# A change to a kernel

A Trainium2 kernel in raw Bass. Each change is traced through the code before it is run; then its result is given, and at the end why.

## The inputs

From the reference program:

~~~python
D_MODEL = 1024
BATCH = 1
SEQ = 256
DEPTH = 1
HEAD_DIM = 64
N_HEADS = D_MODEL // HEAD_DIM
MOBA_HEADS = N_HEADS // 2
DIL_HEADS = N_HEADS - MOBA_HEADS
MOBA_WIDTH = MOBA_HEADS * HEAD_DIM
DIL_WIDTH = DIL_HEADS * HEAD_DIM
MIX_WIDTH = MOBA_WIDTH + DIL_WIDTH
IN_WIDTH = 3 * MIX_WIDTH
MOBA_BLOCK = 256
MOBA_TOPK = 3
MOBA_Q_CHUNK = 32
DIL_PAIRS = ((128, 1), (512, 4), (2048, 16))
DIL_BLOCK = 128
REL_BUCKETS = 32
REL_MAX_EXACT = 16
REL_MAX_DIST = 2048
PEER_HEADS = 8
PEER_N_KEYS = 128
PEER_N_EXPERTS = PEER_N_KEYS * PEER_N_KEYS
PEER_TOPK = 16
PEER_DK = 128
PEER_CHUNK = 128
DEEPNORM_ALPHA = (2 * DEPTH) ** 0.25
DEEPNORM_BETA = (8 * DEPTH) ** -0.25
LN_EPS = 1e-5
NEG_INF = -1e30
kernel_name = "hybrid_moba_dilated_peer_block"
_drawn_inputs = setup_inputs
def setup_inputs(seed: int = 0) -> dict:
    key = jax.random.key(seed)
    ks = jax.random.split(key, 17)
    f32 = jnp.float32
    def nrm(k, shape, s):
        return jax.random.normal(k, shape, f32) * s
    beta = DEEPNORM_BETA
    col_scale = jnp.concatenate([
        jnp.ones((2 * MOBA_WIDTH,), f32), jnp.full((MOBA_WIDTH,), beta, f32),
        jnp.ones((2 * DIL_WIDTH,), f32), jnp.full((DIL_WIDTH,), beta, f32)])
    return {
        "x": nrm(ks[0], (BATCH, SEQ, D_MODEL), 1.0),
        "c": nrm(ks[1], (BATCH, D_MODEL), 1.0),
        "w_ada": nrm(ks[2], (DEPTH, D_MODEL, 6 * D_MODEL), 0.2 * D_MODEL ** -0.5),
        "b_ada": nrm(ks[3], (DEPTH, 6 * D_MODEL), 0.01),
        "w_in": nrm(ks[4], (DEPTH, D_MODEL, IN_WIDTH), D_MODEL ** -0.5) * col_scale,
        "rel_bias": nrm(ks[5], (N_HEADS, REL_BUCKETS), 0.2),
        "gn_moba": 1.0 + nrm(ks[6], (DEPTH, MOBA_WIDTH), 0.02),
        "gn_dil": 1.0 + nrm(ks[7], (DEPTH, DIL_WIDTH), 0.02),
        "w_out": nrm(ks[8], (DEPTH, MIX_WIDTH, D_MODEL), beta * MIX_WIDTH ** -0.5),
        "ln1_g": 1.0 + nrm(ks[9], (DEPTH, D_MODEL), 0.02),
        "ln1_b": nrm(ks[10], (DEPTH, D_MODEL), 0.02),
        "w_q_peer": nrm(ks[11], (DEPTH, D_MODEL, PEER_HEADS * PEER_DK), D_MODEL ** -0.5),
        "sub_keys": nrm(ks[12], (DEPTH, 2, PEER_N_KEYS, PEER_DK // 2), (PEER_DK // 2) ** -0.5),
        "peer_u": nrm(ks[13], (DEPTH, PEER_N_EXPERTS, D_MODEL), beta * D_MODEL ** -0.5),
        "peer_v": nrm(ks[14], (DEPTH, PEER_N_EXPERTS, D_MODEL), beta),
        "ln2_g": 1.0 + nrm(ks[15], (DEPTH, D_MODEL), 0.02),
        "ln2_b": nrm(ks[16], (DEPTH, D_MODEL), 0.02),
    }
def setup_inputs(seed=0):
    import zlib
    import numpy as np
    out = dict(_drawn_inputs(seed))
    spreads = {}
    factors = {'gn_moba': 11.416, 'gn_dil': 12.071, 'ln2_g': 8.351, 'ln2_b': 8.225}
    for name, (base, spread) in spreads.items():
        noise = np.random.default_rng([zlib.crc32(name.encode()), seed]).standard_normal(out[name].shape)
        drawn = base * np.exp(spread * noise) if base else spread * noise
        out[name] = __import__('jax').numpy.asarray(drawn.astype(out[name].dtype))
    for name, factor in factors.items():
        out[name] = (out[name] * factor).astype(out[name].dtype)
    return out
~~~

## The kernel

This version passes the check below. Parts that the changes do not touch are left out, as marked.

~~~python
import math
from contextlib import ExitStack
import numpy as np
import concourse.bass as bass
from concourse import mybir
F32 = mybir.dt.float32
I32 = mybir.dt.int32
U32 = mybir.dt.uint32
ALU = mybir.AluOpType
ACT = mybir.ActivationFunctionType
AX = mybir.AxisListType
P = 128
D = 1024
T = 256
NT = T // P
KC = D // P
HD = 64
NH = 16
CH = 512
BUCKETS = 32
ROW = 384
MASKED = -1e30
ALPHA = 2.0 ** 0.25
EPS = 1e-5
SCALE = HD ** -0.5
PH = 8
NK = 128
TOPK = 16
SLOTS = PH * TOPK
PAIR = 2 * TOPK
TURNS = SLOTS // PAIR
RING = 8
WRING = 4
TAKEN = -3e38
DIAGS = 4
PIECES = 12
EXP_PIECE = 7
READ_HIGH, READ_LOW, READ_ALL = 3, 4, 5
STREAM = [("ada", 0), ("in", 0), ("in", 1), ("ada", 1), ("in", 3), ("ada", 2), ("ada", 3), ("ada", 4), ("in", 2), ("ada", 5),
          ("ada", 6), ("in", 4), ("ada", 7), ("ada", 8), ("in", 5), ("ada", 9), ("out", 0), ("out", 1), ("q", 0),
          ("ada", 10), ("ada", 11), ("q", 1)]
QUARTERS = 4
LN_PLACE, H_PLACE = 4, 5
W_PLACES = [0, LN_PLACE, H_PLACE, 1, 0, 2, 3, 1, 2, 3, 1, LN_PLACE, H_PLACE, 3, 0, H_PLACE, 1, LN_PLACE, 3]
W_ROUND = [W_PLACES[:n].count(place) for n, place in enumerate(W_PLACES)]
W_FIRST = [-1, 2, 2, 0, 0, 0]
NARROW = [0, 1, 6, 7, 4, 5]
WIDE = [2, 3] + NARROW
WIDE_FROM = 42
G1, SH2, SC2, G2 = range(4)
UNITS = [(0, 0, 0, 0), (0, 0, 1, 0), (0, 1, 0, 0), (0, 1, 1, 0), (1, 1, 0, 0), (1, 1, 0, 1), (1, 1, 1, 0), (1, 1, 1, 1),
         (1, 0, 0, 0), (1, 0, 0, 1), (1, 0, 1, 0), (1, 0, 1, 1)]
FIRST = (0, 1)
AFTER_HEAD0 = [("madd", 7), ("piece", 1, 0), ("gelu",)]
PIECED = (0, 3)
PLAN = (
    [("qkz", c, i) for c in range(3) for i in range(2)] + [("wsum", 0), ("bias",), ("warm", 3), ("modc", 0)]
    + [step for h in range(2) for step in (
        ("wsum", h + 1), ("qkh", h, 0, 0), ("qkh", h, 0, 1), ("qkh", h, 1, 0), ("qkh", h, 1, 1), ("qkh", h, 2, 0), ("modc", h + 1), ("qkh", h, 2, 1))]
    + [("wsum", 3), ("qkh", 2, 0, 0), ("qkh", 2, 0, 1), ("qkh", 2, 1, 0), ("qkh", 2, 1, 1), ("qkh", 2, 2, 0), ("modc", 3), ("qkh", 2, 2, 1),
       ("qk", 0, 0), ("qk", 0, 1), ("qk", 1, 0), ("qk", 1, 1),
       ("wsum", 4), ("S", 0), ("S", 1), ("v", 0, 0), ("wsum", 5), ("qk", 2, 0), ("qk", 2, 1), ("Tr", 0), ("Tr", 1), ("PV", 0), ("PV", 1), ("modrow", 0), ("madd", 0),
       ("yT", 0, 0), ("wsum", 6), ("qk", 3, 0), ("modrow", 1), ("madd", 1), ("wsum", 7),
       ("qk", 3, 1), ("modrow", 2), ("madd", 2), ("wsum", 8), ("S", 2), ("S", 3), ("modrow", 3), ("madd", 3), ("wsum", 9), ("v", 1, 0),
       ("modrow", 4), ("madd", 4), ("Tr", 2), ("Tr", 3), ("wsuma", 11), ("wo", 0, 0, 0), ("PV", 2), ("PV", 3), ("ny", 0), ("modrow", 5), ("madd", 5),
       ("yT", 0, 1), ("wo", 0, 0, 1), ("wsuma", 10, 0), ("xa", 0), ("wsuma", 10, 1), ("wo", 0, 1, 0), ("rows2",), ("wo", 0, 1, 1), ("ln1a", 0),
       ("va", 1, 1), ("ln1b", 0), ("hT", 0, 0), ("hT", 0, 1), ("wsumb", 10), ("wsumb", 11), ("q", 0, 0),
       ("s", 0, 0, 0), ("s", 0, 0, 1), ("v", 1, 1), ("modrow", 6), ("madd", 6), ("modrow", 7)]
    + [("piece", 0, 0), ("early",), ("q", 0, 1)] + [("piece", 0, j) for j in range(1, EXP_PIECE)] + [("v", 0, 1)]
    + [("piece", 0, j) for j in range(EXP_PIECE, PIECES)] + AFTER_HEAD0
)
HEAD1 = [(1,), (2, 3), (4,), (5, 6), (7,), (8,), (9, 10), (11,)]
LAG = 2
NARROW_LAG, NARROW_TO = 1, 12
VA_STEPS = 6
BY_DVE = [20, 22, 35, 36, 37] + [i for i in range(48, 112) if i % 16 in (2, 4, 5)]
FOLD = 114
BESIDE = {
    0: [("vcopy", 0, 1), ("S", 4), ("S", 5), ("Tr", 4)], 2: [("PV", 4), ("Tr", 5)], 3: [("s", 0, 1, 0), ("s", 0, 1, 1)], 5: [("PV", 5)],
    6: [("S", 6), ("S", 7)], 8: [("Tr", 6), ("Tr", 7)], 12: [("PV", 6)], 15: [("PV", 7), ("S", 8)], 17: [("S", 9)], 19: [("yT", 1, 1), ("Tr", 8)],
    20: [("Tr", 9)], 23: [("PV", 8)], 25: [("PV", 9), ("S", 10), ("S", 11)], 27: [("q", 0, 2)], 28: [("Tr", 10)], 29: [("s", 0, 2, 0)], 32: [("Tr", 11)],
    34: [("PV", 10), ("s", 0, 2, 1)], 36: [("PV", 11)], 37: [("ny", 1), ("yT", 1, 0)], 38: [("wo", 1, 1, 0), ("wo", 1, 0, 0)],
    40: [("wo", 1, 1, 1), ("wo", 1, 0, 1), ("xa", 1)], 44: [("ln1a", 1)], 47: [("ln1b", 1)], 50: [("hT", 1, 0), ("hT", 1, 1)], 52: [("q", 1, 2)],
    56: [("q", 0, 3)], 60: [("q", 1, 3)], 66: [("s", 0, 3, 0)], 68: [("q", 1, 0)], 70: [("s", 0, 3, 1)], 76: [("q", 1, 1)], 116: [("x1", 0)], 119: [("x1", 1)],
} | {84 + 2 * i + z: [("s", 1, i, z)] for i in range(4) for z in range(2)} | {96 + 2 * j: [("lnb", j // 2, j % 2)] for j in range(8)}
def gather_steps(i):
    turn, s = divmod(i, TOPK)
    out = [("dot", i)]
    if i < len(HEAD1):
        out += [("piece", 1, j) for j in HEAD1[i]]
    head, j = divmod(i - TOPK // 2, TOPK)
    if head >= 0 and head + 2 < NT * PH and j < PIECES:
        out += [("piece", head + 2, j)]
    out += BESIDE.get(i, [])
    if i >= SLOTS:
# ... lines 96 to 102 left out
CHUNK = {key: n for n, key in enumerate(STREAM)}
STEP_BANKS = 6
NO_FILL = ("early", "vcopy", "qkz", "qkh", "warm", "wsumb", "gelu", "ny", "xa", "rows2", "ln1a", "ln1b", "x1", "piece", "madd", "wsum", "wsuma", "dot", "slot", "fold", "ln2a", "ln2b", "ln2c")
OPENED = [("qk",) + s[1:] for s in PLAN if s[0] == "qkz"]
BEGUN = {("va",) + s[1:]: s for s in PLAN if s[0] == "v" and ("va",) + s[1:] in PLAN}
FILLS = OPENED + [BEGUN.get(s, s) for s in PLAN if s[0] not in NO_FILL and s not in OPENED and s not in BEGUN.values()]
APART = [("bias",)] + [("modc", h) for h in range(QUARTERS)] + [("wo", 0, 1, n) for n in range(2)]
PLACE = {s: (n % STEP_BANKS, n // STEP_BANKS) for n, s in enumerate(s for s in FILLS if s not in APART)}
PLACE |= {s: (STEP_BANKS + n % 2, n // 2) for n, s in enumerate(APART)}
RING_AT = [(NARROW[i % len(NARROW)] if i < WIDE_FROM else WIDE[(i - WIDE_FROM) % RING]) for i in range(NT * SLOTS)]
RING_ROUND = [RING_AT[:i].count(r) for i, r in enumerate(RING_AT)]
RING_BEFORE = [max((j for j in range(i) if RING_AT[j] == r), default=None) for i, r in enumerate(RING_AT)]
ENDING = range(NT * SLOTS - 2, NT * SLOTS)
PE_SLOTS = [i for i in range(NT * SLOTS) if i not in BY_DVE]
def unit_heads(u):
    t, g, par, half = UNITS[u]
    b0, n = (0, 4) if t == 0 else (2 * half, 2)
    return b0, n, 8 * g + 4 * par + b0
class Steps:
    def __init__(self, eng, sem):
        self.eng, self.sem, self.n = eng, sem, 0
    def then(self, ins):
        ins.then_inc(self.sem, 1)
        self.n = self.n + 1
    def settle(self):
        self.eng.wait_ge(self.sem, self.n)
def build(nc, A, out):
    ctx = ExitStack()
    with ctx:
        def sb(name, shape, dt=F32):
            return ctx.enter_context(nc.sbuf_tensor(name, shape, dt))
        def sem(name):
            return ctx.enter_context(nc.semaphore(name))
# ... lines 136 to 141 left out
        hT = hT_yT[:].rearrange("p (t k c) -> p k t c", t=NT, k=KC)
        x = sb("x", [P, NT, D])
        QT_h2T = sb("QT_h2T", [P, KC * T])
        QT = QT_h2T[:].rearrange("p (t b c) -> p b t c", t=NT, b=KC)
        h2T = [part.rearrange("p (k c) -> p k c", k=KC) for part in (xT_y[:, 0:D], QT_h2T[:, D:2 * D])]
        KT_qT = sb("KT_qT", [P, KC * T])
        KT = KT_qT[:].rearrange("p (b t) -> p b t", b=KC)
# ... lines 149 to 154 left out
        yT = [part.rearrange("p (k c) -> p k c", k=KC) for part in (h2_0[:], hT_yT[:, D:2 * D])]
# ... lines 156 to 186 left out
        gn = sb("gn", [P, KC])
        skT = sb("skT", [P, NK])
# ... lines 189 to 215 left out
        bank = [ctx.enter_context(nc.psum_tensor(f"bank{i}", [P, CH], F32))[:] for i in range(8)]
# ... lines 217 to 219 left out
        c_in, badac_in, bias_in, consts_in, x_in, rows_in, ln1_in, gnsk_in = (sem(n) for n in (
            "c_in", "badac_in", "bias_in", "consts_in", "x_in", "rows_in", "ln1_in", "gnsk_in"))
# ... lines 222 to 228 left out
        patch_read = sem("patch_read")
# ... lines 230 to 245 left out
        def tile_sum(t):
            return (bank[STEP_BANKS:], bank[:2])[t]
        def spent(eng, i):
            if i in BY_DVE:
                eng.wait_ge(dve_slot_done, BY_DVE.index(i) + 1)
            else:
                eng.wait_ge(slot_done, PE_SLOTS.index(i) + 1)
        def filled(eng, step):
            b, n = PLACE[step]
            eng.wait_ge(bank_full[b], n + 1)
            return bank[b]
        def freed(step):
            return bank_free[PLACE[step][0]]
        def settle_bank(eng, step):
            b, n = PLACE[step]
            eng.wait_ge(bank_free[b], n + 1)
        def arrived(eng, n, z):
            eng.wait_ge(w_in[W_PLACES[n]][z], 16 * (W_ROUND[n] + W_FIRST[W_PLACES[n]]))
        def chunk(eng, key):
            n = CHUNK[key]
            arrived(eng, n, 0)
            arrived(eng, n, 1)
            return places[W_PLACES[n]]
        def query_weights(eng, t, i):
            if t == 0 and i < 2:
                return lambda k, w=chunk(eng, ("q", 0)): w[:, k, :]
            part = "low" if i < 2 else "high"
            eng.wait_ge(wq_in[part], 16 * len(parts[part]))
            w = [tile.rearrange("p (k n) -> p k n", n=CH) for tile in parts[part]]
            return lambda k: w[min(k // 2, 2)][:, k - 2 * min(k // 2, 2), :]
        def scores(t, h, n):
            tile, at = (H_s[:, 2 * D:4 * D], h) if t else ((H_s[:, 0:D], T_h2[:, D:2 * D])[h // 4], h % 4)
            return tile.rearrange("p (h z n) -> p h z n", z=2, n=NK)[:, at:at + n]
        def query_T(t, i):
            return qT_first[i] if t == 0 and i < 2 else qT[:, t, 2 * i:2 * i + 2]
        def summed(eng, c):
            eng.wait_ge(acc_ready, c + 1)
        block = ctx.enter_context(nc.Block())
        @block.sync
        def _(sp):
            sp.dma_start(cin[:], A["c"]).then_inc(c_in, 16)
            def load(key, halves=(0, 1)):
                n = CHUNK[key]
                src = A["w"][n].rearrange("p (k n) -> p k n", k=KC)
                for z in halves:
                    half = slice(KC // 2 * z, KC // 2 * (z + 1))
                    sp.dma_start(places[W_PLACES[n]][:, half], src[:, half]).then_inc(w_in[W_PLACES[n]][z], 16)
            def load_modulation(h):
                dst = places[W_PLACES[CHUNK[("ada", h)]]]
                pieces = range(0, KC, 2 if h in PIECED else KC // 2)
                for k in pieces:
                    rows = slice(k, k + pieces.step)
                    done = piece_in[h, k // 2] if h in PIECED else w_in[W_PLACES[CHUNK[("ada", h)]]][k // 4]
                    for part in range(2):
                        src = A["w"][CHUNK[("ada", 2 * part + h // 2)]].rearrange("p (k n) -> p k n", k=KC)
                        here, there = slice(T * part, T * part + T), slice(T * (h % 2), T * (h % 2) + T)
                        sp.dma_start(dst[:, rows, here], src[:, rows, there]).then_inc(done, 16)
            def load_quarter(c, h):
                n = CHUNK[("in", (0, 1, 3)[c])]
                rows = slice(2 * h, 2 * h + 2)
                src = A["w"][n].rearrange("p (k n) -> p k n", k=KC)
                sp.dma_start(places[W_PLACES[n]][:, rows], src[:, rows]).then_inc(quarter_in[c][h], 16)
            def load_bias(g):
                shifts = bass.AP(A["scratch"].tensor, 1 + NH // 2 * g * ROW, [[1, P], [ROW, NH // 2], [1, T]])
                sp.dma_start(toep[:, NH // 2 * g:NH // 2 * (g + 1)], shifts).then_inc(hankel_in[g], 16)
# ... lines 311 to 338 left out
            summed(sp, 4)
            load(("ada", 6))
            filled(sp, ("qk", 0, 1))
            load(("in", 4))
            filled(sp, ("qk", 1, 1))
            load(("ada", 7))
            load_bias(1)
            summed(sp, 5)
            load(("ada", 8))
            filled(sp, ("qk", 2, 1))
            load(("in", 5))
            def load_patch(c, i):
                src = A["w"][CHUNK[("ada", c)]].rearrange("p (k n) -> p k n", k=KC)
                n = patch_of[c].index((i, 0))
                sp.dma_start(patches[c][i], src[:, n:n + patches[c][i].shape[1]]).then_inc(patch_in[c][i], 16)
            summed(sp, 7)
            load(("ada", 9))
            load(("out", 0), (0,))
            sp.wait_ge(hT_ready, KC)
            for i in range(3):
                load_patch(11, i)
            filled(sp, ("qk", 3, 1))
            load(("out", 1), (0,))
            load(("out", 0), (1,))
            filled(sp, ("S", 3))
            load_patch(10, 0)
            sp.dma_start(x[:], A["x"].rearrange("(t p) c -> p t c", p=P)).then_inc(x_in, 16)
            load(("out", 1), (1,))
            filled(sp, ("v", 1, 0))
            load_patch(10, 1)
            summed(sp, 9)
            sp.dma_start(ln1.rearrange("p r c -> p (r c)"), A["ln"][:, 0:2 * D].broadcast_to([P, 2 * D])).then_inc(ln1_in, 16)
            load_patch(10, 2)
            load(("q", 0))
            def load_part(part, z):
                n = CHUNK[("q", 1 if part == "high" else 0)]
                at = D * (0, 1, 2, 4)[z], D * (0, 1, 2, 4)[z + 1]
                sp.dma_start(parts[part][z], A["w"][n, :, at[0]:at[1]]).then_inc(wq_in[part], 16)
            sp.wait_ge(rows2_ready, 1)
            load_patch(11, 3)
            sp.wait_ge(patch_read, READ_HIGH)
            load_part("high", 0)
            load_part("high", 1)
            sp.wait_ge(patch_read, READ_ALL)
            load_part("high", 2)
            load_part("low", 0)
            settle_bank(sp, ("S", 7))
            load_part("low", 1)
            filled(sp, ("PV", len(UNITS) - 1))
            load_part("low", 2)
            for g in range(2):
# ... lines 390 to 399 left out
        def _(pe):
            def open_bank(step):
                b, n = PLACE[step]
                if n:
                    pe.wait_ge(bank_free[b], n)
                return bank[b], bank_full[b]
            def product(dst, lhs, rhs, n=KC):
                for k in range(n):
                    last = nc.tensor.matmul(dst, lhs(k), rhs(k), start=(k == 0), stop=(k == n - 1))
                return last
# ... lines 410 to 438 left out
            for step in PLAN:
# ... lines 440 to 455 left out
                    nc.tensor.matmul(open_bank(("qk",) + step[1:])[0], ones[:], nought, start=True, stop=False)
# ... lines 457 to 468 left out
                if kind == "bias":
                    pe.wait_ge(bias_in, 48)
                    nc.tensor.matmul(dst[0:NH, 0:ROW], relT[:], onehot, start=True, stop=True).then_inc(full, 1)
                elif kind == "modc":
                    summed(pe, step[1])
                    for j in range(4):
                        last = nc.tensor.matmul(dst[:, j:j + 1], acc[:, step[1], P * j:P * j + P], ones[:, 0:1], start=True, stop=True)
                    last.then_inc(full, 1)
                elif kind == "qk":
                    c, i = step[1:]
                    projection(dst, c, i, [h for h in range(QUARTERS) if ("qkh", h, c, i) not in PLAN]).then_inc(full, 1)
                elif kind in ("v", "va"):
                    g, t = step[1:]
# ... lines 482 to 487 left out
                    if kind == "v":
                        last.then_inc(full, 1)
                elif kind == "lnb":
                    r, n = step[1:]
                    pe.wait_ge(lnw_in, 16)
                    nc.tensor.matmul(dst[:], ones[0:1, :], lnw[0:1, r, CH * n:CH * n + CH], start=True, stop=True).then_inc(full, 1)
                elif kind == "modrow":
                    pe.wait_ge(set_ready, 1)
                    pe.wait_ge(acc_ready, step[1] + 5)
                    nc.tensor.matmul(dst[:], ones[:], acc[:, step[1] % 4, :], start=True, stop=True).then_inc(full, 1)
                elif kind == "S":
                    t, g, par, half = UNITS[step[1]]
# ... lines 500 to 505 left out
                    for j in range(n):
                        last = nc.tensor.matmul(dst[:, keys * j:keys * j + keys], QT[r, 4 * g + b0 + j, t, :],
                                                KT[r, 4 * g + b0 + j, 0:keys], start=True, stop=True)
                    last.then_inc(full, 1)
                elif kind == "Tr":
                    pe.wait_ge(exp_ready, step[1] + 1)
                    pe.wait_ge(consts_in, 32)
                    for j in range(4):
                        last = nc.tensor.transpose(dst[:, P * j:P * j + P], prob[:, step[1] % 2, P * j:P * j + P], ident)
                    last.then_inc(full, 1)
                elif kind == "PV":
                    t, g, par, half = UNITS[step[1]]
# ... lines 518 to 521 left out
                    for j in range(n):
                        c = D // 2 * g + P * (b0 + j) + HD * par
                        for kt in range(t + 1):
                            at = P * ((t + 1) * j + kt)
                            last = nc.tensor.matmul(dst[:, HD * j:HD * j + HD], probT[:, step[1] % 2, at:at + P],
                                                    V_x1[:, kt, c:c + HD], start=(kt == 0), stop=(kt == t))
                    last.then_inc(full, 1)
                elif kind == "yT":
                    t, g = step[1:]
# ... lines 531 to 533 left out
                    for j in range(4):
                        last = nc.tensor.transpose(dst[:, P * j:P * j + P], y[:, t, P * (4 * g + j):P * (4 * g + j) + P], ident)
                    last.then_inc(full, 1)
                elif kind == "wo":
                    t, g, n = step[1:]
                    arrived(pe, CHUNK[("out", n)], g)
                    w = places[W_PLACES[CHUNK[("out", n)]]]
                    settle_bank(pe, ("yT", t, g))
                    product(dst[:], lambda k: yT[t][:, KC // 2 * g + k, :], lambda k: w[:, KC // 2 * g + k, :], KC // 2).then_inc(full, 1)
                elif kind == "hT":
                    t, i = step[1:]
                    pe.wait_ge(h2_ready, 2 * t + i + 1)
                    for j in range(4):
                        last = nc.tensor.transpose(dst[:, P * j:P * j + P], h2[t][:, P * (4 * i + j):P * (4 * i + j) + P], ident)
                    last.then_inc(full, 1)
                elif kind == "q":
                    t, i = step[1:]
                    w = query_weights(pe, t, i)
                    def tokens(k):
                        if k % (KC // 2) == 0:
                            settle_bank(pe, ("hT", t, 2 * k // KC))
                        return h2T[t][:, k, :]
                    for j in range(2):
                        c = P * (2 * (i % 2) + j)
                        last = product(dst[:, P * j:P * j + P], lambda k: w(k)[:, c:c + P], tokens)
                    last.then_inc(full, 1)
                elif kind == "s":
                    t, i, z = step[1:]
                    pe.wait_ge(gnsk_in, 32)
                    settle_bank(pe, ("q", t, i))
                    r = slice(HD * z, HD * z + HD)
                    for j in range(2):
                        last = nc.tensor.matmul(dst[:, P * j:P * j + P], query_T(t, i)[r, j, :], skT[r, :], start=True, stop=True)
                    last.then_inc(full, 1)
        @block.scalar
        def _(act):
            own = Steps(act, act_step)
            for name, dst in (("relT", relT[:]), ("onehot", onehot), ("maskrow", maskrow)):
                nc.scalar.dma_start(dst, A[name]).then_inc(bias_in, 16)
            act.wait_ge(set_ready, 1)
            act.wait_ge(c_in, 16)
            nc.scalar.activation(ctanh[:], cin[:], ACT.Tanh, scale=0.5).then_inc(tanh_ready, 1)
            nc.scalar.dma_start(badac[:], A["b_ada_c"]).then_inc(badac_in, 16)
            act.wait_ge(rows_zero, 1)
            nc.scalar.dma_start(mod[0:1].rearrange("p r c -> p (r c)"), A["b_ada_r"]).then_inc(rows_in, 16)
            settle_bank(act, ("bias",))
            nc.scalar.dma_start(A["scratch"], biasrow).then_inc(biasrow_out, 16)
            nc.scalar.dma_start(ident, A["consts"][:, 0:P]).then_inc(consts_in, 16)
            nc.scalar.dma_start(iota, A["consts"][:, 2 * P:2 * P + TOPK]).then_inc(consts_in, 16)
            nc.scalar.dma_start(gn[:], A["gn"]).then_inc(gnsk_in, 16)
            nc.scalar.dma_start(skT[:], A["skT"]).then_inc(gnsk_in, 16)
            def route_exp(head):
                act.wait_ge(best_ready, head + 1)
                nc.scalar.activation(bexp[:], bdiff[:], ACT.Exp, accum_out=bsum[:, 0:1]).then_inc(bexp_ready, 1)
            def weigh(i):
                r = i % PAIR
                act.wait_ge(dots_ready, i + 1)
                own.then(nc.scalar.activation(gel[:, r:r + 1], pre[:, r:r + 1], ACT.Gelu))
                if i % TOPK == 0:
                    act.wait_ge(g_ready, i // TOPK + 1)
                own.settle()
                ins = nc.scalar.mul(weight[:, r:r + 1], gel[:, r:r + 1], g_all[:, i:i + 1])
# ... lines 596 to 601 left out
                if m >= DIAGS:
                    act.wait_ge(slot_done, m - DIAGS + 1)
                nc.scalar.mul(diag[:, m % DIAGS, :], ident, weight[:, r:r + 1]).then_inc(diag_ready, 1)
            def load_sqrt():
                own.settle()
                own.then(nc.scalar.activation(spare[:], epsc[:], ACT.Sqrt))
            def evacuate(step, dst, src):
                nc.scalar.copy(dst, src).then_inc(freed(step), 1)
            def deviation(i, z):
                load_sqrt()
                act.wait_ge(mean_ready, i + 1)
                own.settle()
                own.then(nc.scalar.activation(junk[:], z, ACT.Square, bias=lnst[:, i, 2:3], accum_out=lnst[:, i, 3:4]))
                own.settle()
                nc.scalar.activation(lnst[:, i, 4:5], lnst[:, i, 3:4], ACT.Sqrt, bias=epsc[:], scale=1.0 / D).then_inc(std_ready, 1)
            for step in PLAN:
                kind = step[0]
                if kind == "madd":
# ... lines 620 to 624 left out
                    else:
                        nc.scalar.activation(part, src[:], ACT.Identity, bias=ones[:, 0:1]).then_inc(freed(("modrow", m)), 1)
                elif kind == "qk":
                    c, i = step[1:]
                    here = slice(4 * (c // 2) + 2 * i, 4 * (c // 2) + 2 * i + 2)
                    src = filled(act, step)[:]
                    if c % 2 == 0:
                        nc.scalar.mul(QT[:, here], src.rearrange("p (j t c) -> p j t c", j=2, t=NT), SCALE).then_inc(freed(step), 1)
                    else:
                        evacuate(step, KT[:, here, :], src.rearrange("p (j t) -> p j t", j=2))
# ... lines 635 to 638 left out
                elif kind == "vcopy":
                    g, t = step[1:]
                    act.wait_ge(patch_read, 1)
                    evacuate(("v", g, t), V_x1[:, t, CH * g:CH * g + CH], filled(act, ("v", g, t))[:])
                elif kind == "S":
                    t = UNITS[step[1]][0]
                    _, n, _ = unit_heads(step[1])
                    keys = P * (t + 1)
                    act.wait_ge(negmax_ready, step[1] + 1)
                    for j in range(n):
                        part = prob[:, step[1] % 2, keys * j:keys * j + keys]
# ... lines 650 to 652 left out
                elif kind == "Tr":
                    if step[1] >= 2:
                        b, n = PLACE[("PV", step[1] - 2)]
                        act.wait_ge(bank_full[b], n + 1)
                    evacuate(step, probT[:, step[1] % 2, :], filled(act, step)[:])
                elif kind == "ny":
                    t = step[1]
                    load_sqrt()
                    for u, unit in enumerate(UNITS):
                        if unit[0] == t:
                            settle_bank(act, ("PV", u))
                    for g in range(2):
                        own.then(nc.scalar.activation(junk[:, 0:CH], y[:, t, CH * g:CH * g + CH], ACT.Square,
                                                      accum_out=ystat[:, t, 0, g:g + 1]))
                        own.settle()
                    nc.scalar.activation(ystat[:, t, 1, :], ystat[:, t, 0, :], ACT.Sqrt, bias=epsc[:],
                                         scale=1.0 / CH).then_inc(sq_ready, 1)
                elif kind == "lnb":
                    r, n = step[1:]
                    evacuate(step, lnw[:, r, CH * n:CH * n + CH], filled(act, step)[:])
                elif kind == "ln1a":
                    t = step[1]
                    deviation(t, x[:, t, :])
                elif kind == "hT":
                    t, i = step[1:]
                    evacuate(step, h2T[t][:, 4 * i:4 * i + 4, :], filled(act, step)[:].rearrange("p (j c) -> p j c", j=4))
                elif kind == "q":
                    t, i = step[1:]
                    evacuate(step, query_T(t, i), filled(act, step)[:, 0:2 * P].rearrange("p (j c) -> p j c", j=2))
                elif kind == "s":
                    t, i, z = step[1:]
                    act.wait_ge(patch_read, READ_LOW)
                    evacuate(step, scores(t, 2 * i, 2)[:, :, z, :], filled(act, step)[:, 0:2 * P].rearrange("p (j n) -> p j n", j=2))
                elif kind == "piece" and step[2] == EXP_PIECE:
                    route_exp(step[1])
                elif kind == "gelu":
                    own.settle()
                    own.then(nc.scalar.activation(spare[:], epsc[:], ACT.Gelu))
                elif kind == "dot":
                    weigh(step[1])
                elif kind == "ln2a":
                    deviation(NT + step[1], V_x1[:, step[1], :])
        @block.vector
        def _(dve):
            own = Steps(dve, dve_step)
            nc.vector.memset(nought, 0.0)
            nc.vector.memset(ones[:], 1.0)
            nc.vector.memset(epsc[:], EPS).then_inc(set_ready, 1)
            dve.wait_ge(tanh_ready, 1)
            own.then(nc.vector.tensor_scalar(ctanh[:], ctanh[:], 1.0, 0.5, ALU.add, ALU.mult))
            own.settle()
            nc.vector.tensor_tensor(cact[:], ctanh[:], cin[:], ALU.mult).then_inc(cact_ready, 1)
            def add_residual(i, gate, f, res, z):
                halves = [slice(CH * n, CH * n + CH) for n in range(2)]
                own.settle()
                for n in range(2):
                    src, ready, taken = f[n]
                    dve.wait_ge(*ready)
                    nc.vector.tensor_tensor(acc[:, n, :], src, gate[:, halves[n]], ALU.mult).then_inc(taken[0], 1)
                    dve.wait_ge(*taken)
                    own.then(nc.vector.scalar_tensor_tensor(z[:, halves[n]], res[:, halves[n]], ALPHA,
# ... lines 714 to 717 left out
            def gate(t, g, n):
                half = slice(CH * n, CH * n + CH)
                src = filled(dve, ("wo", t, g, n))
                nc.vector.scalar_tensor_tensor(acc[:, n, :], src, ystat[:, t, 2, g:g + 1], mod[:, G1, half],
                                               ALU.mult, ALU.mult).then_inc(freed(("wo", t, g, n)), 1)
                settle_bank(dve, ("wo", t, g, n))
                return half
            def centre(i, z, gain, dst):
                dve.wait_ge(mean_ready, i + 1)
                own.then(nc.vector.scalar_tensor_tensor(dst, z, lnst[:, i, 2:3], gain, ALU.add, ALU.mult))
            def inverse(i):
                dve.wait_ge(std_ready, i + 1)
                nc.vector.reciprocal(lnst[:, i, 5:6], lnst[:, i, 4:5]).then_inc(inverse_ready, 1)
            def scale(i, centred, offset, dst):
                own.settle()
                dve.wait_ge(inverse_ready, i + 1)
                return nc.vector.scalar_tensor_tensor(dst, centred, lnst[:, i, 5:6], offset, ALU.mult, ALU.add)
            def dot(i):
                r = RING_AT[i]
                dve.wait_ge(slot_in[r], 16 * (RING_ROUND[i] + 1))
                nc.vector.tensor_tensor_reduce(ring[:, r, 0:D], ring[:, r, 0:D], h2[i // SLOTS], 1.0, 0.0,
                                               ALU.mult, ALU.add, pre[:, i % PAIR:i % PAIR + 1]).then_inc(dots_ready, 1)
            def add_slot(i):
                m, r = BY_DVE.index(i), i % PAIR
                dve.wait_ge(weight_ready, m + 1)
                values = ring[:, RING_AT[i], D:2 * D]
                if m == 0:
                    ins = nc.vector.tensor_scalar(dve_sum, values, weight[:, r:r + 1], None, ALU.mult)
                else:
                    dve.wait_ge(dve_slot_done, m)
                    ins = nc.vector.scalar_tensor_tensor(dve_sum, values, weight[:, r:r + 1], dve_sum, ALU.mult, ALU.add)
                ins.then_inc(dve_slot_done, 1)
            def route(head, piece):
                t, h = divmod(head, PH)
                both = scores(t, h, 1)[:, 0]
                square = [P, TOPK, TOPK]
                rows = slice(TOPK // 2, TOPK) if head == 0 else slice(0, TOPK)
                own.settle()
                if piece == 0:
                    dve.wait_ge(consts_in, 32)
                    for z in range(2):
                        settle_bank(dve, ("s", t, h // 2, z))
                    for z in range(2):
                        own.then(nc.vector.max(v16[:, z, 0:8], both[:, z, :]))
                elif piece == 1:
                    for z in range(2):
                        own.then(nc.vector.match_replace(swork[:, z, :], v16[:, z, 0:8], both[:, z, :], TAKEN))
                    if head > 0:
                        own.then(nc.vector.max_index(i16[:, 0, 0:8], v16[:, 0, 0:8], both[:, 0, :]))
                elif piece == 2:
                    for z in range(2):
                        own.then(nc.vector.max(v16[:, z, 8:16], swork[:, z, :]))
                    if head > 0:
                        own.then(nc.vector.max_index(i16[:, 1, 0:8], v16[:, 1, 0:8], both[:, 1, :]))
                elif piece == 3:
                    if head == 0:
                        filled(dve, ("modrow", 6))
                    own.then(nc.vector.tensor_tensor(cand[:, 0, :].rearrange("p (i j) -> p i j", i=TOPK),
                                                     v16[:, 0, :].unsqueeze(2).broadcast_to(square),
                                                     v16[:, 1, :].unsqueeze(1).broadcast_to(square), ALU.add))
                    own.then(nc.vector.max_index(i16[:, 0, 8:16], v16[:, 0, 8:16], swork[:, 0, :]))
                elif piece == 4:
                    own.then(nc.vector.max(best[:, 0:8], cand[:, 0, :]))
                    own.then(nc.vector.max_index(i16[:, 1, 8:16], v16[:, 1, 8:16], swork[:, 1, :]))
                elif piece == 5:
                    own.then(nc.vector.match_replace(cand[:, 1, :], best[:, 0:8], cand[:, 0, :], TAKEN))
                    if head > 0:
                        own.then(nc.vector.max_index(pos[:, 0:8], best[:, 0:8], cand[:, 0, :]))
                elif piece == 6:
# ... lines 787 to 794 left out
                else:
                    hand_over(head, rows)
                    dve.wait_ge(bexp_ready, head + 1)
                    own.then(nc.vector.reciprocal(bsum[:, 1:2], bsum[:, 0:1]))
                    own.settle()
                    nc.vector.tensor_scalar(g_all[:, TOPK * head:TOPK * head + TOPK], bexp[:], bsum[:, 1:2], None, ALU.mult).then_inc(g_ready, 1)
            def split_positions(rows):
                own.then(nc.vector.tensor_scalar(pij[:, 0, rows], pos[:, rows], 4, None, ALU.logical_shift_right))
                own.then(nc.vector.tensor_scalar(pij[:, 1, rows], pos[:, rows], TOPK - 1, None, ALU.bitwise_and))
            def places_of(rows, part):
                n = rows.stop - rows.start
                cube = [P, 2, n, TOPK]
                if part == 1:
                    if rows.start:
                        filled(dve, ("modrow", 7))
                    own.then(nc.vector.tensor_tensor(eq[:, :, rows, :], pij[:, :, rows].unsqueeze(3).broadcast_to(cube),
                                                     iota.unsqueeze(1).unsqueeze(1).broadcast_to(cube), ALU.is_equal))
                elif part == 2:
                    own.then(nc.vector.tensor_tensor(eq[:, :, rows, :], eq[:, :, rows, :], i16[:].unsqueeze(2).broadcast_to(cube), ALU.mult))
                else:
                    own.then(nc.vector.tensor_reduce(eij[:, :, rows], eq[:, :, rows, :], AX.X, ALU.add))
            def hand_over(head, rows):
                here = slice(TOPK * head + rows.start, TOPK * head + rows.stop)
                ins = nc.vector.scalar_tensor_tensor(e_all[:, here], eij[:, 0, rows], float(NK), eij[:, 1, rows], ALU.mult, ALU.add)
                ins.then_inc(e_ready, 1)
                if head == NT * PH - 1:
                    dve.wait_ge(e_ready, NT * PH + 1)
                    last = e_all[:, ENDING[0]:NT * SLOTS]
                    nc.vector.tensor_scalar(e_last[:, 0, :], last, 2.0, None, ALU.mult)
                    nc.vector.tensor_scalar(e_last[:, 1, :], last, 2.0, 1.0, ALU.mult, ALU.add).then_inc(e_last_ready, 1)
            for step in PLAN:
                kind = step[0]
                if kind == "bias":
                    dve.wait_ge(bias_in, 48)
                    src = filled(dve, step)
                    nc.vector.tensor_tensor(biasrow[:, ::-1], src[0:NH, 0:ROW], maskrow, ALU.add).then_inc(freed(step), 1)
                elif kind == "modc":
                    h = step[1]
# ... lines 833 to 838 left out
                    here = [tile[:].rearrange("p (s k) -> p s k", s=2)[:, :, per * h:per * h + per] for tile in (modc, badac)]
                    nc.vector.tensor_tensor(here[0], src, here[1], ALU.add).then_inc(freed(step), 1)
                    settle_bank(dve, step)
                    dve.wait_ge(xT_in[h // 2], 16)
# ... lines 843 to 888 left out
                elif kind == "S":
# ... lines 890 to 902 left out
                    for j in range(n):
                        last = nc.vector.tensor_tensor_reduce(view[:, j, :], src[:, keys * j:keys * j + keys], toep[:, j0 + j, 0:keys][:, ::-1],
                                                              -1.0, -MASKED, ALU.add, ALU.min, negmax[:, u, j:j + 1])
                    last.then_inc(freed(step), 1)
                    settle_bank(dve, step)
                    dve.sem_inc(negmax_ready, 1)
                elif kind == "PV":
# ... lines 910 to 916 left out
                    dst = y[:, t, :].rearrange("p (g b z c) -> p g b z c", g=2, z=2, c=HD)[:, g, b0:b0 + n, par, :]
                    nc.vector.tensor_tensor(dst, src[:, 0:HD * n].rearrange("p (j c) -> p j c", j=n),
                                            prec[:, u, 0:n].unsqueeze(2).broadcast_to([P, n, HD]), ALU.mult).then_inc(freed(step), 1)
                elif kind == "xa":
                    t = step[1]
                    dve.wait_ge(x_in, 16)
                    dve.wait_ge(sq_ready, t + 1)
                    own.then(nc.vector.reciprocal(ystat[:, t, 2, :], ystat[:, t, 1, :]))
                    own.settle()
                    if t == 0:
                        for m in range(2):
                            settle_bank(dve, ("modrow", m))
                            filled(dve, ("modrow", 4 + m))
                    for n in range(2):
                        half = gate(t, FIRST[t], n)
                        own.then(nc.vector.scalar_tensor_tensor(x[:, t, half], x[:, t, half], ALPHA, acc[:, n, :], ALU.mult, ALU.add))
                elif kind == "rows2":
                    dve.wait_ge(ln1_in, 16)
                    for m in range(2, 6):
                        settle_bank(dve, ("modrow", m))
                    own.then(nc.vector.tensor_tensor(ln1[:, 1, :], ln1[:, 1, :], mod[:, SC2, :], ALU.mult))
                    own.settle()
                    own.then(nc.vector.tensor_tensor(mod[:, SC2, :], mod[:, SC2, :], ln1[:, 0, :], ALU.mult))
                    own.settle()
                    nc.vector.tensor_tensor(mod[:, SH2, :], mod[:, SH2, :], ln1[:, 1, :], ALU.add).then_inc(rows2_ready, 1)
                elif kind == "yT":
                    t, g = step[1:]
                    dve.wait_ge(gnsk_in, 32)
                    src = filled(dve, step)
                    nc.vector.tensor_tensor(yT[t][:, 4 * g:4 * g + 4, :], src[:].rearrange("p (j c) -> p j c", j=4),
                                            gn[:, 4 * g:4 * g + 4].unsqueeze(2).broadcast_to([P, 4, P]),
                                            ALU.mult).then_inc(freed(step), 1)
                elif kind == "ln1a":
                    t = step[1]
                    own.settle()
                    for n in range(2):
                        half = gate(t, 1 - FIRST[t], n)
                        own.then(nc.vector.scalar_tensor_tensor(x[:, t, half], x[:, t, half], 1.0, acc[:, n, :],
                                                                ALU.mult, ALU.add, accum_out=lnst[:, t, n:n + 1]))
                    own.settle()
                    nc.vector.tensor_scalar(lnst[:, t, 2:3], lnst[:, t, 0:1], lnst[:, t, 1:2], -1.0 / D,
                                            ALU.add, ALU.mult).then_inc(mean_ready, 1)
                elif kind == "ln1b":
                    t = step[1]
                    dve.wait_ge(rows2_ready, 1)
                    centre(t, x[:, t, :], mod[:, SC2, :], h2[t])
                    inverse(t)
                    for n in range(2):
                        half = slice(CH * n, CH * n + CH)
                        scale(t, h2[t][:, half], mod[:, SH2, half], h2[t][:, half]).then_inc(h2_ready, 1)
                    dve.wait_ge(h2_ready, 2 * t + 2)
# ... lines 968 to 1053 left out
def shape_constants():
    dist = (T - 1) - np.arange(ROW)
    n = np.maximum(dist, 1).astype(np.float32)
    large = BUCKETS // 2 + (np.log(n / 16) / math.log(2048 / 16) * 16).astype(np.int32)
    bucket = np.where(dist < 16, np.maximum(dist, 0), np.minimum(large, BUCKETS - 1))
    onehot = ((np.arange(BUCKETS)[:, None] == bucket) & (dist >= 0)).astype(np.float32)
    times = sum(((dist % d == 0) & (dist >= 0) & (dist <= w)).astype(np.int32) for w, d in ((128, 1), (512, 4), (2048, 16)))
    moba = np.where(dist >= 0, 0.0, MASKED)
    dil = np.where(times > 0, np.log(np.maximum(times, 1)), MASKED)
    maskrow = np.concatenate([np.tile(moba, (NH // 2, 1)), np.tile(dil, (NH // 2, 1))]).astype(np.float32)
    consts = np.concatenate([np.eye(P), np.eye(P)[::-1], np.tile(np.arange(TOPK), (P, 1))], 1).astype(np.float32)
    return onehot, maskrow, consts
def kernel(**inputs):
# ... lines 1067 to 1069 left out
    def columns(v):
        return v.reshape(-1, P).T
    def chunks(w):
        return w.reshape(KC, P, -1, CH).transpose(2, 1, 0, 3).reshape(-1, P, KC * CH)
# ... lines 1074 to 1092 left out
    for name, v in arrays.items():
        v = np.ascontiguousarray(v)
        feeds[f"in_{name}"] = v
        A[name] = nc.dram_tensor(f"in_{name}", v.shape, mybir.dt.from_np(v.dtype), kind="ExternalInput").ap()
    A["scratch"] = nc.dram_tensor("scratch", (NH, ROW), F32, kind="Internal").ap()
    out = nc.dram_tensor("out_x", (1, T, D), F32, kind="ExternalOutput").ap()
# ... lines 1099 to 1102 left out
~~~

## The check

Each version is built for the chip and then run in the instruction-level simulator with its race detector on. The run must end, and the outputs must be finite and agree with the reference within bounds. A version can fail by a data race, a semaphore race, a deadlock, NaN or inf, wrong values, a read of memory that it has not written, or a refusal by the build. The simulator fills memory that was never written with NaN and refuses most reads of bytes that still belong to an earlier tile.

## Change 1, to the kernel above

~~~diff
--- before.py
+++ after.py
@@ -62,11 +62,10 @@
        ("wsum", 4), ("S", 0), ("S", 1), ("v", 0, 0), ("wsum", 5), ("qk", 2, 0), ("qk", 2, 1), ("Tr", 0), ("Tr", 1), ("PV", 0), ("PV", 1), ("modrow", 0), ("madd", 0),
        ("yT", 0, 0), ("wsum", 6), ("qk", 3, 0), ("modrow", 1), ("madd", 1), ("wsum", 7),
        ("qk", 3, 1), ("modrow", 2), ("madd", 2), ("wsum", 8), ("S", 2), ("S", 3), ("modrow", 3), ("madd", 3), ("wsum", 9), ("v", 1, 0),
-       ("modrow", 4), ("madd", 4), ("Tr", 2), ("Tr", 3), ("wsuma", 11), ("wo", 0, 0, 0), ("PV", 2), ("PV", 3), ("ny", 0), ("modrow", 5), ("madd", 5),
-       ("yT", 0, 1), ("wo", 0, 0, 1), ("wsuma", 10, 0), ("xa", 0), ("wsuma", 10, 1), ("wo", 0, 1, 0), ("rows2",), ("wo", 0, 1, 1), ("ln1a", 0),
-       ("va", 1, 1), ("ln1b", 0), ("hT", 0, 0), ("hT", 0, 1), ("wsumb", 10), ("wsumb", 11), ("q", 0, 0),
-       ("s", 0, 0, 0), ("s", 0, 0, 1), ("v", 1, 1), ("modrow", 6), ("madd", 6), ("modrow", 7)]
-    + [("piece", 0, 0), ("early",), ("q", 0, 1)] + [("piece", 0, j) for j in range(1, EXP_PIECE)] + [("v", 0, 1)]
+       ("modrow", 4), ("madd", 4), ("Tr", 2), ("Tr", 3), ("wsuma", 11), ("wsuma", 10, 0), ("wo", 0, 0, 0), ("PV", 2), ("PV", 3), ("ny", 0), ("modrow", 5), ("madd", 5),
+       ("yT", 0, 1), ("wo", 0, 0, 1), ("xa", 0), ("wsuma", 10, 1), ("wo", 0, 1, 0), ("rows2",), ("wo", 0, 1, 1), ("ln1a", 0),
+       ("va", 1, 1), ("ln1b", 0), ("hT", 0, 0), ("hT", 0, 1), ("wsumb", 10), ("wsumb", 11), ("q1", 0), ("s1", 0), ("v", 1, 1), ("modrow", 6), ("madd", 6)]
+    + [("piece", 0, 0), ("early",), ("q1", 1), ("q", 0, 1), ("s1", 1), ("modrow", 7)] + [("piece", 0, j) for j in range(1, EXP_PIECE)] + [("v", 0, 1)]
     + [("piece", 0, j) for j in range(EXP_PIECE, PIECES)] + AFTER_HEAD0
 )
 HEAD1 = [(1,), (2, 3), (4,), (5, 6), (7,), (8,), (9, 10), (11,)]
@@ -357,11 +356,10 @@
             sp.wait_ge(hT_ready, KC)
             for i in range(3):
                 load_patch(11, i)
-            filled(sp, ("qk", 3, 1))
+            filled(sp, ("S", 3))
+            load_patch(10, 0)
             load(("out", 1), (0,))
             load(("out", 0), (1,))
-            filled(sp, ("S", 3))
-            load_patch(10, 0)
             sp.dma_start(x[:], A["x"].rearrange("(t p) c -> p t c", p=P)).then_inc(x_in, 16)
             load(("out", 1), (1,))
             filled(sp, ("v", 1, 0))
@@ -557,6 +555,20 @@
                         c = P * (2 * (i % 2) + j)
                         last = product(dst[:, P * j:P * j + P], lambda k: w(k)[:, c:c + P], tokens)
                     last.then_inc(full, 1)
+                elif kind == "q1":
+                    h = step[1]
+                    w = query_weights(pe, 0, 0)
+                    for i in range(2):
+                        settle_bank(pe, ("hT", 0, i))
+                    product(dst[:, 0:P], lambda k: w(k)[:, P * h:P * h + P], lambda k: h2T[0][:, k, :]).then_inc(full, 1)
+                elif kind == "s1":
+                    h = step[1]
+                    pe.wait_ge(gnsk_in, 32)
+                    settle_bank(pe, ("q1", h))
+                    for z in range(2):
+                        r = slice(HD * z, HD * z + HD)
+                        last = nc.tensor.matmul(dst[:, NK * z:NK * z + NK], query_T(0, 0)[r, h, :], skT[r, :], start=True, stop=True)
+                    last.then_inc(full, 1)
                 elif kind == "s":
                     t, i, z = step[1:]
                     pe.wait_ge(gnsk_in, 32)
@@ -679,6 +691,18 @@
                 elif kind == "q":
                     t, i = step[1:]
                     evacuate(step, query_T(t, i), filled(act, step)[:, 0:2 * P].rearrange("p (j c) -> p j c", j=2))
+                elif kind == "q1":
+                    evacuate(step, query_T(0, 0)[:, step[1], :], filled(act, step)[:, 0:P])
+                elif kind == "s1":
+                    act.wait_ge(patch_read, READ_LOW)
+                    evacuate(step, scores(0, step[1], 1)[:, 0], filled(act, step)[:, 0:2 * NK].rearrange("p (z n) -> p z n", z=2))
+                elif kind == "yT" and step[1:] == (0, 1):
+                    g = step[2]
+                    act.wait_ge(gnsk_in, 32)
+                    src = filled(act, step)
+                    for j in range(4):
+                        last = nc.scalar.mul(yT[0][:, 4 * g + j, :], src[:, P * j:P * j + P], gn[:, 4 * g + j:4 * g + j + 1])
+                    last.then_inc(freed(step), 1)
                 elif kind == "s":
                     t, i, z = step[1:]
                     act.wait_ge(patch_read, READ_LOW)
@@ -755,8 +779,8 @@
                 own.settle()
                 if piece == 0:
                     dve.wait_ge(consts_in, 32)
-                    for z in range(2):
-                        settle_bank(dve, ("s", t, h // 2, z))
+                    for scored in [("s1", head)] if head < 2 else [("s", t, h // 2, z) for z in range(2)]:
+                        settle_bank(dve, scored)
                     for z in range(2):
                         own.then(nc.vector.max(v16[:, z, 0:8], both[:, z, :]))
                 elif piece == 1:
@@ -939,7 +963,7 @@
                     own.then(nc.vector.tensor_tensor(mod[:, SC2, :], mod[:, SC2, :], ln1[:, 0, :], ALU.mult))
                     own.settle()
                     nc.vector.tensor_tensor(mod[:, SH2, :], mod[:, SH2, :], ln1[:, 1, :], ALU.add).then_inc(rows2_ready, 1)
-                elif kind == "yT":
+                elif kind == "yT" and step[1:] != (0, 1):
                     t, g = step[1:]
                     dve.wait_ge(gnsk_in, 32)
                     src = filled(dve, step)
~~~

### Trace

1. Hunks in order.
- PLAN: `("wsuma", 10, 0)` moves ahead of `("wo", 0, 0, 0)`. `q(0,0)`, `s(0,0,0)` and `s(0,0,1)` become `q1 0`, `s1 0`, `q1 1` and `s1 1`. `modrow 7` moves behind `s1 1`. PLACE changes from there on.
- sync: patch 10,0 is issued before `out 1` half 0 and `out 0` half 1, and the wait on `("qk", 3, 1)` goes.
- PE: new `q1` and `s1` (one head each).
- ACT: evacuations for both, plus `yT (0,1)` writing `yT[0]` with `gn` as scale.
- DVE `route`: piece 0 waits on `s1` for heads 0 and 1.
- DVE: `yT (0,1)` removed.

2. New PLACE numbers. The six opened `qk` take 0..5. Then S0=6, S1=7, v00=8, Tr0=9, Tr1=10, PV0=11, PV1=12, modrow0=13, yT00=14, qk30=15, modrow1=16, qk31=17, modrow2=18, S2=19, S3=20, modrow3=21, v10=22, modrow4=23, Tr2=24, Tr3=25, wo000=26, PV2=27, PV3=28, modrow5=29, yT01=30, wo001=31, v11 (begun by `va`)=32, hT00=33, hT01=34. These equal the old ones. New: q1 0=35 (bank 5), s1 0=36 (0), modrow6=37 (1), q1 1=38 (2), q01=39 (3), s1 1=40 (4), modrow7=41 (5), v01=42 (0). There were seven fills from 35 before and there are eight now, so all later ones shift by one bank.

3. Does any opening wait for a release that comes later in the consumers' order? `open_bank` waits `bank_free[b], n`, the release of the fill six earlier.
- 37 needs 31 (wo001), freed by `gate` in `xa 0`. 38 needs v11, whose release lies in left-out ACT lines at its own step, before 38.
- 39 and 40 need hT00 and hT01. 41 needs q1 0. 42 needs s1 0.
- 43 (S4) needs modrow6, whose `madd 6` stands in PLAN. 44 needs q1 1, 45 (Tr4) needs q01, 46 (PV4) needs s1 1.
- 47 (Tr5, trip 2) needs modrow7, freed at `madd 7` in AFTER_HEAD0, ahead of the gather trips. 48 needs v01, freed by `vcopy` in trip 0.

No cycle among these.

4. A middle and the last stretch. Trip 38 opens wo110=74 and wo100=75, and trip 40 opens 76 and 77. `xa 1` frees the g=1 pair at trip 40 and `ln1a 1` the g=0 pair at 44. The next fills, hT10=78 and hT11=79 at trip 50, need 72 and 73, long free. q12=80 needs 74, and q03=81 needs 75 at trip 56, after 44. The s(1,i,z) are 87..94 and lnb 95..102. The last, lnb(3,1)=102, lands on bank 0; formerly it was 101 on bank 5.

5. Can `tile_sum(1)`, which is `bank[:2]`, meet lnb(3,1) in bank 0? The slot code is left out. For the ACT copy, `evacuate` runs at trip 110. The first diagonal of tile 1 is made by ACT at trip 128, behind it in ACT's FIFO, and signals `diag_ready`, the handoff of the weights PE multiplies with. Its exact wait is in the left-out slot code, but slot 128 consumes a diagonal produced after that copy. Whether left-out code fixes a count for bank 0 (17 fills before, 18 now) cannot be seen, and printed helpers compute counts from PLACE.

6. `q1`: `product(dst[:, 0:P], ...)` forms eight products, K=128, N=128, lhs columns 128h..128h+127. Old `q (0,0)` used c = 0 and 128 for j = 0, 1, so h=0,1 give the same columns. The tokens need both hT settles, and both are waited before the first product. `chunk(eng, ("q", 0))` waits for both halves. ACT copies to `query_T(0, 0)[:, h, :]`, [128,128] on each side.

7. `s1`: lhs `query_T(0,0)[r, h, :]`, with `skT[r, :]` on the same 64 partitions, writes columns 128z..128z+127. It waits on `settle_bank(pe, ("q1", h))`. The evacuation views 256 columns as (z n) and writes `scores(0, h, 1)[:, 0]`, [128,2,128], the layout `route` reads as `both[:, z, :]`. The `READ_LOW` wait is kept. Each matmul starts its own group with disjoint columns and nothing accumulates, so cleared written-bits in the bank lose nothing.

8. `route`: head 0 waits `s1 0`, whose single release follows both z. Head 1's piece 0 in AFTER_HEAD0 waits `s1 1`. Heads 2 and 3 wait `s(0,1,z)` as before. For head 2, trip 8 starts piece 0 while s01z stand at trip 3. Printed code no longer names `("s",0,0,z)` or `("q",0,0)`; the PE `s` branch names q(t,i) for remaining steps only.

9. `modrow 7` is later. Does DVE overwrite `acc[:, 3]` first? Head 0's `places_of` part 1 has rows.start = 8 and runs `filled(dve, ("modrow", 7))`. The fill stands before piece 1 in PE order and needs only bank 5 and `acc_ready` 12. `cand` in piece 3 is guarded by modrow 6. Both guards follow PLACE.

10. Could ACT and PE deadlock around `q1 1`? PE order is q1 1, q01, s1 1. ACT evacuates q1 1 first, then q01, then waits for s1 1. PE's s1 1 needs only the first evacuation. `early` is left out.

11. sync: `out 1` half 0 goes to place 4, last read by `qk 3`. Its gate is now `filled(sp, ("S", 3))`. The qk 3,1 matmuls precede S3 in PE order, and the Trainium skill's TensorE page says matmuls complete in program order. S3 also reads the K tile that ACT copied from them. `out 0` half 1 goes to place 1, held by ada 6, whose sum is covered by `summed(sp, 7)`. Patch 10,0 keeps its S3 gate. S3 needs none of the delayed loads, so no loop forms.

12. `wsuma (10,0)` earlier: the counter `patch_read` has thresholds 1, 3, 4, 5. The read order 11, (10,0), (10,1), b10, b11 is unchanged, so each threshold means the same reads. Its patch needs only S3, already behind. Its accumulator row 10 % 4 = 2 was read by modrow 2, three modrows back. The body is left out.

13. ACT's `yT (0,1)`: `nc.scalar.mul` from PSUM with `gn[:, 4 * g + j:...]`, a [128,1] fp32 scale as `weigh` already uses, written to SBUF, is legal. `gn` is waited with `gnsk_in, 32`. Only the last of four instructions increments; the ScalarE queue is strict FIFO, and the PSUM page has an engine-attached update fire on completion. PE's `wo (0,1,n)` has `settle_bank(pe, ("yT", t, g))`. The DVE branch excludes exactly this step, so bank 0 gets one release for fill 30.

14. Does the new writer race with DVE on `h2_0`? An earlier DVE use of those bytes precedes DVE's PV3 in its program. The PE transposes read `y` made there, and ACT waits for their fill. Afterwards `ln1a` on DVE waits both `wo (0,1,n)` fills before `ln1b` writes `h2[0]`, so ACT's write and PE's reads are both behind.

15. `qT_first[0]` is now read by s1 1 after q01 has filled, whereas all its reads formerly ended before. Printed code shows no reuse keyed on q01. The `q 0` weights are still last read by q01. Ring-load waits are left out.

16. Weighing: no printed line yields a fault. The riskiest new access is ACT's write of `yT[0]`, closed by `settle_bank(pe, ("yT", t, g))` and the `wo` fills DVE waits on. What remains uncertain is a left-out wait keyed to an old bank or step. The forecast is a pass.

Verdict before the run: it passes the check (chance of passing: 80 in 100).

### Result

The version failed with a data race.

~~~text
PsumBankConflict: PSUM bank conflict (core 0): PE WRITE(bank0) and the earlier PE WRITE(bank0) both use PSUM bank 0, partitions 0-31, and nothing orders them: the earlier instruction is PE instruction #271 and engine PE is only synchronized with PE instructions through #270. PSUM collision: two Tensor Engine matmuls from different row tiles (stationary operands at SBUF partitions 0 and 64, tiling mode 64x128) write the same PSUM bank quadrant (partitions 0-127 and 0-127) without ordering. The PE array runs different row tiles of one tiling mode concurrently; on trn2 this is NRT error 1004 (PSUM_COLLISION) at 4 or more fp32 columns per matmul and silently wrong sums at 1-2 columns.
Prior Instruction I-576 :  PE Matmult wait:S[bank_free5]>=6 out=[dt.float32@bank0_set:[[512, 128], [1, 128]]] in=[dt.float32@skT_set:[[128, 64], [1, 128]], dt.float32@acc_set+512:[[2048, 64], [1, 128]]] start_tensor_calc=True stop_tensor_calc=True tile_size=(64, 128) tile_position=(0, 0) 
Current Instruction I-577 :  PE Matmult out=[dt.float32@bank0_set+128:[[512, 128], [1, 128]]] in=[dt.float32@skT_set+8192:[[128, 64], [1, 128]], dt.float32@acc_set+131584:[[2048, 64], [1, 128]]] start_tensor_calc=True stop_tensor_calc=True tile_size=(64, 128) tile_position=(64, 0)  update:S[bank_full0]++1
~~~

## Trying a fix

The message names PE instructions I-576 and I-577, both writing bank 0 partitions 0-127: columns 0-127 from `skT` partitions 0-63 at tile position (0, 0), and columns 128-255 from partitions 64-127 at (64, 0). They are the two turns of `for z in range(2)` in the `s1` branch that the change added, for head 0 (fill 36, bank 0). The old `s` step gave each z its own bank. The PSUM page of the Trainium skill says that different row tiles may not access one bank at the same time, even at disjoint columns. Queue order and disjoint columns are therefore not enough. A repair can give each z its own bank or let the first matmul finish before the second starts. A semaphore inside the branch does that and leaves PLACE alone; two steps would shift every later bank. Printed `S` and `s` keep one row range per bank.

~~~diff
--- before.py
+++ after.py
@@ -227,4 +227,5 @@
         v_half = sem("v_half")
         patch_read = sem("patch_read")
+        s1_low_done = sem("s1_low_done")
         patch_in = {c: [sem(f"patch_in{c}_{i}") for i in range(len(patches[c]))] for c in patches}
         wq_in = {"high": sem("wq_high_in"), "low": sem("wq_low_in")}
@@ -569,4 +570,7 @@
                         r = slice(HD * z, HD * z + HD)
                         last = nc.tensor.matmul(dst[:, NK * z:NK * z + NK], query_T(0, 0)[r, h, :], skT[r, :], start=True, stop=True)
+                        if z == 0:
+                            last.then_inc(s1_low_done, 1)
+                            pe.wait_ge(s1_low_done, h + 1)
                     last.then_inc(full, 1)
                 elif kind == "s":
~~~

The low matmul of each head raises `s1_low_done` on completion, and PE waits for 1 at head 0 and 2 at head 1 before the high one, so the two row tiles never overlap. Head 1's increment comes after head 0's wait, and the wait needs nothing from another engine, so neither a race nor a loop follows. The bank counts stay. One more semaphore is taken. Faults behind this one, in left-out slot or `early` code, remain the main risk. Chance of passing: 83 in 100.

The patched version passed the check.

The run confirms that ordering the two halves ends the conflict, and that no second fault shows in the check; the patched version was not run on a chip. The patch cures the fault. It gives up the overlap of the two row tiles, which the `s` step allows by using a fill per z. The change's other hunks passed together; none was run alone.

## Why change 1 failed

Two matmuls from different row tiles of one tiling mode must not write one bank quadrant unordered. The message prints the rule and the Trainium skill's PSUM page states it; on a chip, by the same page, the penalty is error 1004 from 4 fp32 columns per matmul, and each matmul here writes 128. Before the change, `("s", 0, 0, 0)` and `("s", 0, 0, 1)` were consecutive fills, so the two row tiles wrote neighbouring banks.

The trace in hindsight. Step 7 is where the fault was missed. It noted the rows ("on the same 64 partitions") and both column ranges in one bank, then closed with "Each matmul starts its own group with disjoint columns and nothing accumulates". That answers only the written-bits question; the step never asked which row tile each z selects.

The printed code showed it. `HD * z` gives start partitions 0 and 64, while `NK * z` keeps both outputs in one `dst`. The kernel's own `s` step carries z in its name, and the hunk merged what that naming kept apart.

Step 11 cites completion in program order for PE. That serves its qk-before-S question, but such order does not stop row tiles from running together. The fill numbers of steps 2 to 4 recount correctly. Step 16's "no printed line yields a fault" falls with step 7, and it ranked the ACT write of `yT[0]` as riskiest, ahead of the real one.

To carry over. When a change merges matmuls with K below 128 into one PSUM bank, write down each one's start partition: different row tiles of one tiling mode must not write one bank quadrant unordered, even on disjoint columns and on the same engine.
